# A change to a kernel

A Trainium2 kernel in Tile for eight cores. Each change is traced through the code before it is run; then its result is given, and at the end why.

## The inputs

From the reference program:

~~~python
D_MODEL = 2048
BATCH = 1
SEQ = 256
DEPTH = 2
N_A_LAYERS = DEPTH // 2
N_B_LAYERS = DEPTH - N_A_LAYERS
SSM_EXPAND = 2
D_INNER = SSM_EXPAND * D_MODEL
SSM_HEAD_DIM = 64
SSM_HEADS = D_INNER // SSM_HEAD_DIM
SSM_GROUPS = 8
SSM_HEADS_PER_GROUP = SSM_HEADS // SSM_GROUPS
SSM_STATE = 128
CONV_K = 4
SSD_CHUNK = 256
CONV_DIM = D_INNER + 2 * SSM_GROUPS * SSM_STATE
A_IN_DIM = D_INNER + CONV_DIM + SSM_HEADS
GNORM_GROUPS = SSM_GROUPS
ATT_HEADS = 16
ATT_HEAD_DIM = D_MODEL // ATT_HEADS
ATT_WIDTH = ATT_HEADS * ATT_HEAD_DIM
B_IN_DIM = 2 * ATT_WIDTH
KV_DIM = 2 * ATT_WIDTH
MOBA_BLOCK = 256
MOBA_TOPK = 3
Q_CHUNK = 32
ROPE_THETA = 10000.0
EPS = 1e-5
kernel_name = "yoco_mamba2_moba_hybrid"
_drawn_inputs = setup_float32
def setup_float32(seed: int = 0) -> dict:
    key = jax.random.key(0)
    ks = jax.random.split(key, 20)
    f32 = jnp.float32
    def nrm(k, shape, scale):
        return jax.random.normal(k, shape, f32) * scale
    def gain(k, shape):
        return 1.0 + 0.01 * jax.random.normal(k, shape, f32)
    dt = jnp.exp(jax.random.uniform(ks[5], (N_A_LAYERS, SSM_HEADS), f32)
                 * (math.log(0.1) - math.log(0.001)) + math.log(0.001))
    dt_bias = dt + jnp.log(-jnp.expm1(-dt))
    return {
        "x": jax.random.normal(ks[0], (BATCH, SEQ, D_MODEL), f32),
        "a_norm_g": gain(ks[1], (N_A_LAYERS, D_MODEL)),
        "a_w_in": nrm(ks[2], (N_A_LAYERS, D_MODEL, A_IN_DIM), D_MODEL ** -0.5),
        "a_conv_w": nrm(ks[3], (N_A_LAYERS, CONV_K, CONV_DIM), CONV_K ** -0.5),
        "a_conv_b": nrm(ks[4], (N_A_LAYERS, CONV_DIM), 0.01),
        "a_dt_bias": dt_bias,
        "a_A_log": jnp.log(jax.random.uniform(ks[6], (N_A_LAYERS, SSM_HEADS), f32, 1.0, 16.0)),
        "a_D": 1.0 + 0.1 * jax.random.normal(ks[7], (N_A_LAYERS, SSM_HEADS), f32),
        "a_gnorm_g": gain(ks[8], (N_A_LAYERS, D_INNER)),
        "a_w_out": nrm(ks[9], (N_A_LAYERS, D_INNER, D_MODEL), D_INNER ** -0.5),
        "kv_norm_g": gain(ks[10], (D_MODEL,)),
        "w_kv": nrm(ks[11], (D_MODEL, KV_DIM), D_MODEL ** -0.5),
        "b_norm_g": gain(ks[12], (N_B_LAYERS, D_MODEL)),
        "b_w_in": nrm(ks[13], (N_B_LAYERS, D_MODEL, B_IN_DIM), D_MODEL ** -0.5),
        "b_w_out": nrm(ks[14], (N_B_LAYERS, ATT_WIDTH, D_MODEL), ATT_WIDTH ** -0.5),
        "final_norm_g": gain(ks[15], (D_MODEL,)),
    }
def setup_float32(seed=0):
    import zlib
    import numpy as np
    out = dict(_drawn_inputs(seed))
    spreads = {}
    factors = {'a_norm_g': 5.022,
     'a_conv_b': 5.757,
     'a_gnorm_g': 7.993,
     'kv_norm_g': 8.0,
     'b_norm_g': 8.0,
     'final_norm_g': 166.176,
     'a_D': 12.813}
    for name, (base, spread) in spreads.items():
        noise = np.random.default_rng([zlib.crc32(name.encode()), seed]).standard_normal(out[name].shape)
        drawn = base * np.exp(spread * noise) if base else spread * noise
        out[name] = __import__('jax').numpy.asarray(drawn.astype(out[name].dtype))
    for name, factor in factors.items():
        out[name] = (out[name] * factor).astype(out[name].dtype)
    return out
def setup_inputs():
    return {k: jnp.asarray(v).astype(jnp.bfloat16) for k, v in setup_float32(0).items()}
~~~

## The kernel

This version passes the check below.

~~~python
from contextlib import ExitStack
import numpy as np
import ml_dtypes
import concourse.bass as bass
from concourse import mybir
BF = mybir.dt.bfloat16
F = mybir.dt.float32
H = mybir.dt.float16
AL = mybir.AluOpType
AF = mybir.ActivationFunctionType
AX = mybir.AxisListType
GROUPS = [list(range(8))]
EPS = 1e-5
def input_shard_spec():
    return {
        "a_w_out": (None, None, ("core_a", "core_b", "hbm")),
        "b_w_out": (None, None, ("core_a", "core_b", "hbm")),
        "final_norm_g": (("core_a", "core_b", "hbm"),),
        "a_gnorm_g": (None, ("core_a", "core_b", "hbm")),
        "a_D": (None, ("core_a", "core_b", "hbm")),
        "a_dt_bias": (None, ("core_a", "core_b", "hbm")),
        "a_A_log": (None, ("core_a", "core_b", "hbm")),
    }
def _consts():
    ident = np.eye(128, dtype=np.float32)
    t = np.arange(128)
    up = (t[:, None] <= t[None, :]).astype(np.float32)
    u01 = np.concatenate([up, np.ones((128, 128), np.float32)], axis=1)
    low = (t[:, None] > t[None, :]).astype(np.float32)
    inv = 10000.0 ** (-np.arange(0, 128, 2, dtype=np.float64) / 128)
    ang = np.arange(256, dtype=np.float64)[:, None] * inv[None, :]
    cos, sin = np.cos(ang), np.sin(ang)
    cosf = cos.reshape(2, 128, 64)
    sinf = np.concatenate([-sin, sin], axis=1).reshape(2, 128, 128)
    cb = np.concatenate([u01, low], axis=1)
    ch = np.concatenate([cosf[0], cosf[1], sinf[0], sinf[1]], axis=1)
    return ident.astype(ml_dtypes.bfloat16), cb.astype(ml_dtypes.bfloat16), ch.astype(np.float16)
def kernel(tc, ins, outs):
    nc = tc.nc
    out = outs[0]
    ib_np, cb_np, ch_np = _consts()
    c_ib = nc.inline_tensor(ib_np, name="c_ib")
    c_bf = nc.inline_tensor(cb_np, name="c_bf")
    c_h = nc.inline_tensor(ch_np, name="c_h")
    x = ins["x"][0]
    w_in = ins["a_w_in"][0]
    ET = mybir.EngineType
    with tc.sbuf_pool(name="sb", bufs=1) as sb, \
            tc.psum_pool(name="pb", bufs=4) as pb, tc.psum_pool(name="pt", bufs=2) as pt, \
            tc.psum_pool(name="pm", bufs=2) as pm, ExitStack() as es:
        esa = es.enter_context(ExitStack())
        sa = esa.enter_context(tc.sbuf_pool(name="sa", bufs=1))
        wk = esa.enter_context(tc.sbuf_pool(name="wka", bufs=2))
        def S(name, shape, dt=BF, tag=None):
            return sb.tile(shape, dt, name=name, tag=tag or name)
        def SA(name, shape, dt=BF):
            return sa.tile(shape, dt, name=name)
        xs_in = SA("x_tok", [128, 2, 2048])
        idb = S("idb", [128, 128])
        cbt = S("cbt", [128, 384])
        mneg = S("mneg", [128, 128])
        cht = S("cht", [128, 384], H)
        idh = S("idh", [128, 128], H)
        maskt = S("maskt", [128, 128], H)
        rowa = SA("rowa", [16, 128])
        rows = SA("rows", [5, 768])
        rowk = SA("rowk", [36, 128])
        wx = [S("wx%d" % i, [128, 4, 512], tag="w%d" % i) for i in range(4)]
        wz = [S("wzk%d" % i, [128, 4, 512], tag="wz%d" % i) for i in range(4)]
        wbc = [S("wbc%d" % b, [128, 16, 128], tag="bc%d" % b) for b in range(2)]
        wd = SA("wd", [128, 16, 8])
        wo = S("wo", [128, 32, 256])
        wq0 = [S("wq0%d" % i, [128, 8, 256]) for i in range(4)]
        xown = S("xown", [128, 2, 256])
        fg = S("fg", [128, 256])
        par = S("par", [128, 3, 8])
        Y = [S("Y%d" % i, [128, 8, 256], H) for i in range(4)]
        RG = [S("RG%d" % h, [128, 8, 1], F) for h in range(2)]
        X = [S("X0", [128, 2, 8, 128], H), S("X1", [128, 8, 256], H)]
        QX = [S("QX%d" % h, [128, 8, 256], H) for h in range(2)]
        SS = [S("SS%d" % h, [128, 8, 1], F) for h in range(2)]
        O = [S("O%d" % i, [128, 8, 128], H) for i in range(4)]
        FN = [S("FN%d" % i, [128, 2, 8, 65], F) for i in range(2)]
        cc = es.enter_context(tc.collective(replica_groups=GROUPS, sems=14,
                                            shared_outs=[t[:] for t in Y + RG + X + SS + O + FN]))
        es.enter_context(tc.manual_schedule(engines={ET.PE, ET.Activation, ET.DVE, ET.SP, ET.Pool}))
        semi = [0]
        pend = []
        def allgather(dst, src, more=False):
            if pend:
                s, inc, dsts = pend.pop()
            else:
                s, inc, dsts = cc.sems[semi[0]], 0, []
                semi[0] += 1
            inc += cc.remote_dma_broadcast_einops(dst, src, remote_sem=s, repeat="R p f -> S p R f")
            dsts = dsts + [dst]
            if more:
                pend.append((s, inc, dsts))
            else:
                cc.wait_inc(s, inc, acquire=dsts)
        XC = ((0, 512), (512, 1024), (1024, 1536), (1536, 2048))
        pidp = nc.gpsimd.partition_id()
        nc.scalar.dma_start(out=idb[:], in_=c_ib[:, :])
        nc.scalar.preload_act_table_set("natural_log_exp_and_others")
        for a, b in XC:
            nc.sync.dma_start(out=xs_in[:, :, a:b], in_=x[:, a:b].rearrange("(h p) c -> p h c", p=128))
            if a == 0:
                nc.sync.dma_start(out=rowa[:], in_=ins["a_norm_g"][0].rearrange("(k c) -> k c", c=128))
        pid = nc.sync.partition_id()
        dum = S("dum", [128, 512])
        nc.vector.memset(dum[:], 0.0)
        cw = ins["a_conv_w"][0]
        cbias = ins["a_conv_b"]
        nc.gpsimd.dma_start(out=rows[0:4, 512:768].rearrange("t (a c) -> t a c", a=2),
                            in_=cw[:, 4096:6144].rearrange("t (a g c) -> t a g c", a=2, g=8)[:, :, bass.ds(pidp, 1), :].rearrange("t a g c -> t a (g c)"))
        nc.gpsimd.dma_start(out=rows[4:5, 512:768].rearrange("t (a c) -> t a c", a=2),
                            in_=cbias[:, 4096:6144].rearrange("t (a g c) -> t a g c", a=2, g=8)[:, :, bass.ds(pidp, 1), :].rearrange("t a g c -> t a (g c)"))
        nc.gpsimd.dma_start(out=rows[0:4, 0:512], in_=cw[:, bass.ds(pidp * 512, 512)])
        nc.gpsimd.dma_start(out=rows[4:5, 0:512], in_=cbias[:, bass.ds(pidp * 512, 512)])
        nc.gpsimd.dma_start(out=par[:, 2], in_=ins["a_D"][0:1, :].broadcast_to([128, 8]))
        nc.gpsimd.dma_start(out=rowk[32:36, :], in_=ins["a_gnorm_g"][0].rearrange("(k c) -> k c", c=128))
        nc.gpsimd.dma_start(out=rowk[0:16, :], in_=ins["kv_norm_g"].rearrange("(k c) -> k c", c=128))
        nc.gpsimd.dma_start(out=rowk[16:32, :], in_=ins["b_norm_g"][0].rearrange("(k c) -> k c", c=128))
        nc.gpsimd.tensor_copy(idh[:], idb[:])
        nc.gpsimd.tensor_copy(xown[:], xs_in[:, :, bass.ds(pidp * 256, 256)])
        def wld(dst, src):
            nc.sync.dma_start(out=dst, in_=src.rearrange("(k p) c -> p k c", p=128))
        def ld_x(k, a, b):
            wld(wx[k][:, :, a:b], w_in[k * 512:k * 512 + 512, bass.ds(pid * 512 + (4096 + a), b - a)])
        ld_x(0, 0, 256)
        ld_x(0, 256, 512)
        nc.sync.dma_start(out=par[:, 0], in_=ins["a_dt_bias"][0:1, :].broadcast_to([128, 8]))
        nc.sync.dma_start(out=par[:, 1], in_=ins["a_A_log"][0:1, :].broadcast_to([128, 8]))
        ld_x(1, 0, 256)
        ld_x(1, 256, 512)
        wld(wd[:], w_in[:, bass.ds(pid * 8 + 10240, 8)])
        ld_x(2, 0, 512)
        nc.sync.dma_start(out=cbt[:], in_=c_bf[:, :])
        ld_x(3, 0, 512)
        wld(wbc[0][:], w_in[:, bass.ds(pid * 128 + 8192, 128)])
        wld(wbc[1][:], w_in[:, bass.ds(pid * 128 + 9216, 128)])
        nc.sync.dma_start(out=cht[:], in_=c_h[:, :])
        for k in range(0, 16, 4):
            wld(wz[k // 4][:], w_in[k * 128:k * 128 + 512, bass.ds(pid * 512, 512)])
        wot = ins["a_w_out"][0]
        for k in range(0, 32, 16):
            wld(wo[:, k:k + 16], wot[k * 128:k * 128 + 2048, :])
        wkv = ins["w_kv"]
        bwi = ins["b_w_in"][0]
        wld(wq0[2][:], wkv[0:1024, bass.ds(pid * 256, 256)])
        ident = idb[:]
        u01 = cbt[:, 0:256]
        low = cbt[:, 256:384]
        identh = idh[:]
        mask = maskt[:]
        cosf = [cht[:, 0:64], cht[:, 64:128]]
        sinf = [cht[:, 128:256], cht[:, 256:384]]
        ones = S("ones", [128, 1])
        nc.vector.memset(ones[:], 1.0)
        nhalf = S("nhalf", [128, 2], F)
        nc.vector.memset(nhalf[:], -0.5)
        ub = SA("ub", [128, 6, 260], H)
        nc.vector.memset(ub[:, :, 0:4], 0.0)
        def warm(n):
            for _ in range(n):
                pw = pm.tile([128, 512], F, name="pw", tag="m")
                nc.tensor.matmul(pw[:], lhsT=dum[:, 0:128], rhs=dum[:], start=True, stop=True)
        warm(5)
        ga = SA("ga", [128, 16], F)
        pga = pt.tile([128, 512], BF, name="pga", tag="tr")
        nc.tensor.transpose(pga[:, 0:16], rowa[:], ident[0:16, 0:16])
        nc.vector.tensor_scalar(ga[:], pga[:, 0:16], 2.0 ** -4, None, op0=AL.mult)
        ssx = S("ssx", [128, 2, 4], F)
        hT = SA("hT", [128, 16, 256], H)
        hTs = SA("hTs", [128, 16, 256], H)
        def sumsq(c, h, eng):
            a, b = XC[c]
            jk = wk.tile([128, 512], BF, name="jk", tag="jk%d" % eng)
            xd = xs_in[:, h, a:b]
            if eng == 0:
                nc.scalar.activation(jk[:], xd, AF.Square, accum_out=ssx[:, h, c:c + 1])
            else:
                nc.vector.scalar_tensor_tensor(jk[:], xd, 1.0, xd, op0=AL.mult, op1=AL.mult, accum_out=ssx[:, h, c:c + 1])
        for kk in range(8):
            pool, tag = ((pb, "big"), (pb, "big"), (pt, "tr"), (pm, "m"))[kk // 2]
            ph = pool.tile([128, 2, 256], BF, name="ph", tag=tag)
            for i in range(2):
                k = kk * 2 + i
                for h in range(2):
                    nc.tensor.transpose(ph[:, i, h * 128:(h + 1) * 128], xs_in[:, h, k * 128:(k + 1) * 128], ident)
            if kk % 2 == 0:
                nc.vector.tensor_tensor(hT[:, 2 * kk:2 * kk + 2], ph[:], ga[:, 2 * kk:2 * kk + 2].unsqueeze(2).broadcast_to([128, 2, 256]), op=AL.mult)
            else:
                for i in range(2):
                    k = kk * 2 + i
                    nc.scalar.activation(hT[:, k], ph[:, i], AF.Copy, scale=ga[:, k:k + 1])
                if kk < 4:
                    sumsq(kk // 2, 0, 0)
                    sumsq(kk // 2, 1, 1)
        for c in (2, 3):
            sumsq(c, 0, 0)
            sumsq(c, 1, 1)
        msx = S("msx", [128, 2], F)
        nc.vector.tensor_reduce(msx[:], ssx[:], axis=AX.X, op=AL.add)
        msy = S("msy", [128, 2], F)
        nc.vector.tensor_scalar(msy[:], msx[:], 2.0 ** -8 / 2048, EPS * 2.0 ** -8, op0=AL.mult, op1=AL.add)
        rx = S("rx", [128, 2], F)
        nc.gpsimd.tensor_tensor(rx[:], msy[:], nhalf[:], op=AL.pow)
        pxs = {}
        def proj_xs(j, k0, k1):
            if k0 == 0:
                pxs[j] = pb.tile([128, 256], F, name="pxs", tag="big")
            for k in range(k0, k1):
                nc.tensor.matmul(pxs[j][:], lhsT=wx[k // 4][:, k % 4, j * 128:(j + 1) * 128], rhs=hT[:, k],
                                 start=(k == 0), stop=(k == 15))
        for j in range(4):
            proj_xs(j, 0, 4)
        aneg = S("aneg", [128, 8], F)
        nc.scalar.activation(aneg[:], par[:, 1], AF.Exp)
        for j in range(2):
            proj_xs(j, 4, 8)
        for j in range(2, 4):
            proj_xs(j, 4, 8)
        pcv = pm.tile([128, 160], BF, name="pcv", tag="m")
        for j in range(6):
            nc.tensor.transpose(pcv[:, j * 16:j * 16 + 5], rows[:, j * 128:(j + 1) * 128], ident[0:5, 0:5])
        nc.tensor.transpose(pcv[:, 96:132], rowk[:], ident[0:36, 0:36])
        cvec2 = S("cvec2", [128, 4], F)
        gsrc = S("gsrc", [128, 2, 16], F)
        cvec = SA("cvec", [128, 6, 5], F)
        nc.vector.tensor_copy(cvec[:], pcv[:, 0:96].rearrange("p (j t) -> p j t", j=6)[:, :, 0:5])
        nc.vector.tensor_copy(gsrc[:].rearrange("p a b -> p (a b)"), pcv[:, 96:128])
        nc.vector.tensor_scalar(cvec2[:], pcv[:, 128:132], 2.0 ** -10, None, op0=AL.mult)
        pdt = pm.tile([128, 512], F, name="pdt", tag="m")
        for k in range(16):
            for h in range(2):
                nc.tensor.matmul(pdt[:, h * 8:h * 8 + 8], lhsT=hT[:, k, h * 128:(h + 1) * 128], rhs=wd[:, k],
                                 start=(k == 0 and h == 0), stop=(k == 15), skip_group_check=True)
        rx16 = S("rx16", [128, 2], H)
        nc.vector.tensor_copy(rx16[:], rx[:])
        prb = pm.tile([128, 512], F, name="prb", tag="m")
        for h in range(2):
            nc.tensor.matmul(prb[:, h * 128:(h + 1) * 128], lhsT=rx16[:, h:h + 1].broadcast_to([128, 128]), rhs=ident,
                             start=(h == 0), stop=True, skip_group_check=True)
        rbc = S("rbc", [128, 256], H)
        nc.scalar.copy(rbc[:], prb[:, 0:256])
        def scale_h(q):
            nc.vector.tensor_tensor(hTs[:, 4 * q:4 * q + 4], hT[:, 4 * q:4 * q + 4], rbc[:].unsqueeze(1).broadcast_to([128, 4, 256]), op=AL.mult)
        pbc = [pt.tile([128, 256], F, name="pbc", tag="tr") for _ in range(2)]
        def proj_b(b, k0, k1):
            for k in range(k0, k1):
                nc.tensor.matmul(pbc[b][:], lhsT=wbc[b][:, k], rhs=hTs[:, k], start=(k == 0), stop=(k == 15))
        for j in range(4):
            proj_xs(j, 8, 12)
        for j in range(4):
            proj_xs(j, 12, 16)
        G = S("G", [128, 2, 16, 128])
        def gain_rows(c, a, b):
            nc.scalar.copy(G[:, c, a:b], gsrc[:, c, a:b].unsqueeze(2).broadcast_to([128, b - a, 128]))
        dcv = SA("dcv", [128, 2, 4, 128])
        dts = S("dts", [128, 2, 8], F)
        for h in range(2):
            nc.vector.scalar_tensor_tensor(dts[:, h], pdt[:, h * 8:h * 8 + 8], rx[:, h:h + 1], par[:, 0], op0=AL.mult, op1=AL.add)
        scale_h(0)
        dab = S("dab", [128, 2, 8], F)
        nc.scalar.activation(dab[:], dts[:], AF.Abs)
        dex = S("dex", [128, 2, 8], F)
        nc.scalar.activation(dex[:], dab[:], AF.Exp, scale=-1.0)
        dln = S("dln", [128, 2, 8], F)
        nc.scalar.activation(dln[:], dex[:], AF.Ln, bias=1.0)
        dt = S("dt", [128, 2, 8], F)
        nc.vector.scalar_tensor_tensor(dt[:], dts[:], 0.0, dln[:], op0=AL.max, op1=AL.add)
        av = S("av", [128, 2, 8])
        nc.vector.scalar_tensor_tensor(av[:], dt[:], -1.0, aneg[:].unsqueeze(1).broadcast_to([128, 2, 8]), op0=AL.mult, op1=AL.mult)
        La = SA("La", [128, 2, 8, 128])
        for q in range(4):
            eng = nc.vector if q < 2 else nc.gpsimd
            eng.tensor_tensor(La[:, :, 2 * q:2 * q + 2], low.unsqueeze(1).unsqueeze(1).broadcast_to([128, 2, 2, 128]),
                              av[:, :, 2 * q:2 * q + 2].unsqueeze(3).broadcast_to([128, 2, 2, 128]), op=AL.mult)
        for q in range(1, 4):
            scale_h(q)
        for t in range(4):
            nc.gpsimd.tensor_scalar(dcv[:, 0, t], ident, cvec[:, 5, t:t + 1], None, op0=AL.mult)
        for t in range(4):
            nc.gpsimd.tensor_scalar(dcv[:, 1, t], ident, cvec[:, 3, t:t + 1], None, op0=AL.mult)
        nc.gpsimd.tensor_scalar(maskt[:], cbt[:, 0:128], 2.0 ** -5, None, op0=AL.mult)
        dcol = S("dcol", [128, 4], F)
        dpar = par[:, 2].rearrange("p (j i) -> p j i", i=2)
        nc.gpsimd.tensor_scalar(dcol[0:64, :], dpar[0:64, :, 0], 2.0 ** -5, None, op0=AL.mult)
        nc.gpsimd.tensor_scalar(dcol[64:128, :], dpar[64:128, :, 1], 2.0 ** -5, None, op0=AL.mult)
        dD = SA("dD", [128, 4, 128], H)
        for j in range(4):
            nc.gpsimd.tensor_scalar(dD[:, j], ident, dcol[:, j:j + 1], None, op0=AL.mult)
        cx = SA("cx", [128, 6, 256], H)
        accs = {}
        def conv_dve(*tiles):
            for j in tiles:
                accs[j] = wk.tile([128, 256], H, name="cacc", tag="cacc%d" % j)
                nc.vector.tensor_scalar(accs[j][:], ub[:, j, 4:260], cvec[:, j, 3:4], cvec[:, j, 4:5], op0=AL.mult, op1=AL.add)
            for t in (2, 1, 0):
                for j in tiles:
                    nacc = wk.tile([128, 256], H, name="cacc", tag="cacc%d" % j)
                    nc.vector.scalar_tensor_tensor(nacc[:], ub[:, j, 1 + t:257 + t], cvec[:, j, t:t + 1], accs[j][:], op0=AL.mult, op1=AL.add)
                    accs[j] = nacc
        def silu_dve(j):
            nc.scalar.activation(cx[:, j], accs[j][:], AF.Silu)
        def conv_pe(j, d):
            pcn = pt.tile([128, 256], F, name="pcn", tag="tr")
            for t in (3, 2, 1, 0):
                nc.tensor.matmul(pcn[:], lhsT=dcv[:, d, t], rhs=ub[:, j, 1 + t:257 + t], start=(t == 3), stop=(t == 0))
            accs[j] = pcn
        def silu_pe(j):
            nc.scalar.activation(cx[:, j], accs[j][:], AF.Silu, bias=cvec[:, j, 4:5])
        ed = SA("ed", [128, 8, 3, 128], H)
        mt = ed
        def decay(r):
            pd = pm.tile([128, 512], F, name="pd", tag="m")
            nc.tensor.matmul(pd[:, 0:256], lhsT=La[:, 0, r], rhs=u01, start=True, stop=False, skip_group_check=True)
            nc.tensor.matmul(pd[:, 128:256], lhsT=av[:, 1, r:r + 1].broadcast_to([128, 128]), rhs=u01[:, 0:128],
                             start=False, stop=True, skip_group_check=True)
            nc.tensor.matmul(pd[:, 256:384], lhsT=La[:, 1, r], rhs=u01[:, 0:128], start=False, stop=True, skip_group_check=True)
            nc.scalar.activation(ed[:, r].rearrange("p a b -> p (a b)"), pd[:, 0:384], AF.Exp)
        cbx = {}
        def mixes(r, eng):
            eng.tensor_tensor(mt[:, r:r + 2], ed[:, r:r + 2], cbx["m"][:].unsqueeze(1).broadcast_to([128, 2, 3, 128]), op=AL.mult)
        xdt = SA("xdt", [128, 2, 8, 64], H)
        def xdt_pair(q):
            px = pt.tile([128, 2, 2, 128], H, name="px", tag="tr")
            for h in range(2):
                for i in range(2):
                    nc.tensor.transpose(px[:, h, i], cx[:, 2 * q + i, h * 128:(h + 1) * 128], identh)
            for h in range(2):
                nc.vector.tensor_tensor(xdt[:, h, 4 * q:4 * q + 4], px[:, h].rearrange("p j (i d) -> p (j i) d", i=2),
                                        dt[:, h, 4 * q:4 * q + 4].unsqueeze(2).broadcast_to([128, 4, 64]), op=AL.mult)
        def y_pair(h, q):
            blocks = [(0, 0)] if h == 0 else [(0, 1), (1, 2)]
            for i in range(2):
                j = 2 * q + i
                nc.tensor.matmul(py[h, q][:, i], lhsT=dD[:, j], rhs=cx[:, j, h * 128:(h + 1) * 128],
                                 start=(i == 0), stop=False, skip_group_check=True)
                for r in (2 * j, 2 * j + 1):
                    po = (r % 2) * 64
                    for n, (s, b) in enumerate(blocks):
                        nc.tensor.matmul(py[h, q][po:po + 64, i], lhsT=xdt[:, s, r], rhs=mt[:, r, b],
                                         start=False, stop=(n == len(blocks) - 1), skip_group_check=True)
        yg = [SA("yg%d" % h, [128, 4, 128], F) for h in range(2)]
        gate_sz = [[None, None], [None, None]]
        def gate_z(h, q):
            zp = pz[h, q][:]
            sz = wk.tile([128, 2, 128], H, name="sz", tag="sz%d" % q)
            nc.scalar.activation(sz[:], zp, AF.Silu)
            gate_sz[h][q] = sz
        def gate_y(h, q):
            yn = wk.tile([128, 2, 128], H, name="yn", tag="yn")
            for i in range(2):
                nc.vector.scalar_tensor_tensor(yn[:, i], py[h, q][:, i], cvec2[:, 2 * q + i:2 * q + i + 1], gate_sz[h][q][:, i],
                                               op0=AL.mult, op1=AL.mult)
            allgather(Y[2 * h + q][:], yn[:].rearrange("p a b -> p (a b)"), more=(q == 1))
            nc.vector.tensor_tensor(yg[h][:, 2 * q:2 * q + 2], py[h, q][:], gate_sz[h][q][:], op=AL.mult)
            sq = wk.tile([128, 2, 128], BF, name="sq", tag="sq%d" % q)
            nc.scalar.activation(sq[:], yg[h][:, 2 * q:2 * q + 2], AF.Square)
            return sq
        def gate_norm(h, sqs):
            pss = pm.tile([128, 512], F, name="pss", tag="m")
            for j in range(4):
                nc.tensor.matmul(pss[:, 0:1], lhsT=sqs[j // 2][:, j % 2], rhs=ones[:], start=(j == 0), stop=(j == 3))
            ms = wk.tile([128, 1], F, name="ms", tag="ms")
            nc.vector.tensor_scalar(ms[:], pss[:, 0:1], 2.0 ** -20 / 512, EPS * 2.0 ** -30, op0=AL.mult, op1=AL.add)
            rg = wk.tile([128, 1], F, name="rg", tag="rg")
            nc.gpsimd.tensor_tensor(rg[:], ms[:], nhalf[:, 0:1], op=AL.pow)
            allgather(RG[h][:], rg[:])
        py = {}
        pz = {}
        def proj_z(h, j, k0=0, k1=16):
            if j % 2 == 0 and k0 == 0:
                pz[h, j // 2] = pb.tile([128, 2, 128], F, name="pz", tag="big")
            for k in range(k0, k1):
                nc.tensor.matmul(pz[h, j // 2][:, j % 2], lhsT=wz[k // 4][:, k % 4, j * 128:(j + 1) * 128], rhs=hTs[:, k, h * 128:(h + 1) * 128],
                                 start=(k == 0 and j % 2 == 0), stop=(k == 15), skip_group_check=True)
        for j in range(4):
            nc.vector.tensor_tensor(ub[:, j, 4:260], pxs[j][:], rbc[:], op=AL.mult)
        decay(0)
        decay(1)
        proj_b(0, 0, 8)
        decay(2)
        decay(3)
        proj_b(0, 8, 16)
        conv_dve(0, 1)
        nc.scalar.copy(ub[:, 4, 4:260], pbc[0][:])
        decay(4)
        decay(5)
        proj_b(1, 0, 4)
        decay(6)
        decay(7)
        nc.scalar.preload_act_table_set("silu_and_others")
        proj_b(1, 4, 16)
        conv_dve(4, 2)
        nc.scalar.copy(ub[:, 5, 4:260], pbc[1][:])
        for j in range(2):
            proj_z(0, j, 0, 4)
        conv_pe(5, 0)
        conv_pe(3, 1)
        silu_dve(0)
        silu_dve(4)
        silu_pe(5)
        silu_dve(1)
        silu_pe(3)
        silu_dve(2)
        gain_rows(0, 0, 8)
        wq1 = [S("wq1%d" % i, [128, 8, 256], tag="w%d" % i) for i in range(4)]
        def ld_vz(i):
            w, c0 = ((wkv, 2048), (bwi, 2048))[i // 2]
            k = (i % 2) * 8
            nc.gpsimd.dma_start(out=wq1[i][:], in_=w[k * 128:k * 128 + 1024, bass.ds(pidp * 256 + c0, 256)].rearrange("(k p) c -> p k c", p=128))
        def ld_k(i):
            nc.gpsimd.dma_start(out=wq0[2 + i][:], in_=wkv[i * 1024:i * 1024 + 1024, bass.ds(pidp * 256, 256)].rearrange("(k p) c -> p k c", p=128))
        def ld_wb(i):
            nc.gpsimd.dma_start(out=wb[i][:], in_=ins["b_w_out"][0, i * 1024:i * 1024 + 1024, :].rearrange("(k p) c -> p k c", p=128))
        def y_tile(h, q):
            py[h, q] = pb.tile([128, 2, 128], F, name="py", tag="big")
            y_pair(h, q)
        for j in range(2):
            proj_z(0, j, 4, 8)
        pcb = pm.tile([128, 512], F, name="pcb", tag="m")
        nc.tensor.matmul(pcb[:, 0:256], lhsT=cx[:, 4, 0:128], rhs=cx[:, 5], start=True, stop=True, skip_group_check=True)
        nc.tensor.matmul(pcb[:, 256:384], lhsT=cx[:, 4, 128:256], rhs=cx[:, 5, 128:256], start=False, stop=True, skip_group_check=True)
        cbm = SA("cbm", [128, 3, 128], H)
        nc.vector.tensor_tensor(cbm[:, 0], pcb[:, 0:128], mask, op=AL.mult)
        nc.vector.tensor_scalar(cbm[:, 1], pcb[:, 128:256], 2.0 ** -5, None, op0=AL.mult)
        cbx["m"] = cbm
        nc.vector.tensor_tensor(cbm[:, 2], pcb[:, 256:384], mask, op=AL.mult)
        mixes(0, nc.vector)
        mixes(2, nc.vector)
        mixes(4, nc.gpsimd)
        mixes(6, nc.gpsimd)
        mtmp = SA("mtmp", [128, 128])
        nc.gpsimd.tensor_tensor(mtmp[:], low, ident, op=AL.add)
        nc.gpsimd.tensor_scalar(mneg[:], mtmp[:], -1.0, 1e30, op0=AL.add, op1=AL.mult)
        proj_z(0, 2, 0, 8)
        for k0 in (8, 12):
            proj_z(0, 0, k0, k0 + 4)
            proj_z(0, 1, k0, k0 + 4)
        proj_z(0, 2, 8, 16)
        xdt_pair(0)
        proj_z(0, 3)
        gate_z(0, 0)
        y_tile(0, 0)
        xdt_pair(1)
        gain_rows(0, 8, 12)
        gate_z(0, 1)
        gain_rows(0, 12, 16)
        sq0 = gate_y(0, 0)
        proj_z(1, 0)
        y_tile(0, 1)
        sq1 = gate_y(0, 1)
        gain_rows(1, 0, 4)
        proj_z(1, 1)
        y_tile(1, 0)
        gate_norm(0, (sq0, sq1))
        ld_k(1)
        gate_z(1, 0)
        gain_rows(1, 4, 8)
        gain_rows(1, 8, 16)
        sq0 = gate_y(1, 0)
        proj_z(1, 2)
        proj_z(1, 3)
        gate_z(1, 1)
        y_tile(1, 1)
        sq1 = gate_y(1, 1)
        wb = [S("wb%d" % i, [128, 8, 256], tag="wz%d" % i) for i in range(2)]
        xn = S("xn", [128, 2, 256], H)
        acc = [S("acc%d" % i, [128, 256], F) for i in range(2)]
        pws = {}
        def w_group(h, r):
            w_mm(h, r)
            w_acc(h, r)
        def w_mm(h, r):
            pws[h, r] = pw = pb.tile([128, 256], F, name="pwo", tag="big")
            for j in range(4):
                nc.tensor.matmul(pw[:], lhsT=Y[2 * h + j // 2][:, r, (j % 2) * 128:(j % 2 + 1) * 128], rhs=wo[:, 4 * r + j],
                                 start=(j == 0), stop=(j == 3))
        def w_acc(h, r):
            pw = pws[h, r]
            c = RG[h][:, r]
            if r == 0:
                nc.vector.scalar_tensor_tensor(acc[0][:], pw[:], c, xown[:, h], op0=AL.mult, op1=AL.add)
            elif r == 1:
                nc.scalar.activation(acc[1][:], pw[:], AF.Copy, scale=c)
            else:
                a = acc[r % 2]
                nc.vector.scalar_tensor_tensor(a[:], pw[:], c, a[:], op0=AL.mult, op1=AL.add)
        def w_sum(h):
            nc.vector.tensor_tensor(xn[:, h], acc[0][:], acc[1][:], op=AL.add)
        def x_send(h):
            pxt = pt.tile([128, 2, 128], H, name="pxt", tag="tr")
            for ct in range(2):
                nc.tensor.transpose(pxt[:, ct], xn[:, h, ct * 128:(ct + 1) * 128], identh)
            g = wk.tile([128, 2, 128], H, name="gx", tag="gx")
            if h == 0:
                for ct in range(2):
                    nc.scalar.copy(g[:, ct], pxt[:, ct])
                    allgather(X[0][:, ct], g[:, ct])
            else:
                nc.scalar.copy(g[:], pxt[:])
                allgather(X[1][:], g[:].rearrange("p a b -> p (a b)"), more=True)
        def ss_send(h):
            sq = wk.tile([128, 256], BF, name="sqn", tag="sqn")
            ssp = wk.tile([128, 1], F, name="ssp", tag="ssp")
            nc.scalar.activation(sq[:], xn[:, h], AF.Square, accum_out=ssp[:])
            allgather(SS[h][:], ssp[:])
        KX = [S("KX%d" % h, [128, 8, 256], H, tag="bc%d" % h) for h in range(2)]
        def gain_x(h, c, i0=0, i1=4):
            for i in range(i0, i1):
                if h == 0:
                    nc.vector.tensor_tensor((KX, QX)[c][0][:, 2 * i:2 * i + 2].rearrange("p r (t n) -> p r t n", t=2),
                                            X[0][:, :, 2 * i:2 * i + 2].rearrange("p t r n -> p r t n"),
                                            G[:, c, 4 * i:4 * i + 4].rearrange("p (r t) n -> p r t n", t=2), op=AL.mult)
                    continue
                nc.vector.tensor_tensor((KX, QX)[c][h][:, 2 * i:2 * i + 2].rearrange("p a b -> p (a b)"),
                                        X[h][:, 2 * i:2 * i + 2].rearrange("p a b -> p (a b)"),
                                        G[:, c, 4 * i:4 * i + 4].rearrange("p a b -> p (a b)"), op=AL.mult)
        def gain_k0(t, i, act=False):
            out = KX[0][:, 4 * i:4 * i + 4, t * 128:(t + 1) * 128]
            if act:
                for r in range(4):
                    k = 8 * i + 2 * r + t
                    nc.scalar.activation(out[:, r], X[0][:, t, 4 * i + r], AF.Copy, scale=gsrc[:, 0, k:k + 1])
            else:
                nc.vector.tensor_tensor(out, X[0][:, t, 4 * i:4 * i + 4],
                                        G[:, 0].rearrange("p (r t) n -> p r t n", t=2)[:, 4 * i:4 * i + 4, t], op=AL.mult)
        for r in range(4):
            w_group(0, r)
        gate_norm(1, (sq0, sq1))
        nc.scalar.preload_act_table_set("exp_and_others")
        esa.close()
        wk = es.enter_context(tc.sbuf_pool(name="wkb", bufs=2, reuse_waits="tile"))
        def ld_q(i):
            nc.vector.memset(wq0[i][:, 0, 0:1], 0.0)
            wld(wq0[i][:], bwi[i * 1024:i * 1024 + 1024, bass.ds(pid * 256, 256)])
        w_group(0, 4)
        ld_q(0)
        for r in range(5, 8):
            w_group(0, r)
        w_sum(0)
        w_group(1, 0)
        w_mm(1, 1)
        x_send(0)
        w_acc(1, 1)
        ss_send(0)
        ld_vz(0)
        ld_vz(1)
        w_group(1, 2)
        ld_q(1)
        for r in range(3, 6):
            w_group(1, r)
        w_mm(1, 6)
        w_mm(1, 7)
        gain_k0(0, 0)
        gain_k0(0, 1)
        w_acc(1, 6)
        gain_k0(1, 0)
        gain_k0(1, 1, act=True)
        w_acc(1, 7)
        w_sum(1)
        KT = S("KT", [128, 2, 2, 128], H)
        V = S("V", [128, 2, 256], H)
        SC = 128 ** -0.5
        A = [{}, {}]
        def rn_chain(h):
            d = A[h]
            ssum = wk.tile([128, 1], F, name="ssum", tag="ssum")
            nc.vector.tensor_reduce(ssum[:], SS[h][:].rearrange("p a b -> p (a b)"), axis=AX.X, op=AL.add)
            msn = wk.tile([128, 1], F, name="msn", tag="msn")
            nc.vector.tensor_scalar(msn[:], ssum[:], 1.0 / 2048, EPS, op0=AL.mult, op1=AL.add)
            d["rn"] = rn = wk.tile([128, 1], F, name="rn", tag="rn")
            nc.gpsimd.tensor_tensor(rn[:], msn[:], nhalf[:, 0:1], op=AL.pow)
            d["pqk"] = {i: pb.tile([128, 256], F, name="pqk", tag="big") for i in (1, 0)}
            d["rq"] = {}
            d["pv"] = pb.tile([128, 256], F, name="pv", tag="big")
            d["pz"] = pb.tile([128, 256], F, name="pz2", tag="big")
        def rn_post(h):
            d = A[h]
            d["rnh"] = rnh = wk.tile([128, 1], F, name="rnh", tag="rnh")
            nc.vector.tensor_scalar(rnh[:], d["rn"][:], 0.5, None, op0=AL.mult)
            d["rn16"] = rn16 = wk.tile([128, 1], H, name="rn16", tag="rn16")
            nc.vector.tensor_copy(rn16[:], d["rn"][:])
        def rn_bcast(h):
            d = A[h]
            prn = pm.tile([128, 512], F, name="prn", tag="m")
            nc.tensor.matmul(prn[:, 0:128], lhsT=d["rn16"][:, 0:1].broadcast_to([128, 128]), rhs=identh, start=True, stop=True)
            d["rnb"] = rnb = wk.tile([128, 128], F, name="rnb", tag="rnb")
            nc.scalar.copy(rnb[:], prn[:, 0:128])
        def lx(t, k):
            return t[:, k // 2, (k % 2) * 128:(k % 2 + 1) * 128]
        def proj_qk(h, i):
            src = QX[h] if i == 0 else KX[h]
            ks = list(range(0, 16, 2)) + list(range(9, 16, 2)) + list(range(1, 8, 2)) if (h, i) == (0, 1) else range(16)
            for k in ks:
                nc.tensor.matmul(A[h]["pqk"][i][:], lhsT=lx(src, k), rhs=wq0[2 * i + k // 8][:, k % 8],
                                 start=(k == ks[0]), stop=(k == ks[-1]))
        def proj_v(h, k0=0, k1=16):
            for k in range(k0, k1):
                nc.tensor.matmul(A[h]["pv"][:], lhsT=lx(KX[h], k), rhs=wq1[k // 8][:, k % 8],
                                 start=(k == 0), stop=(k == 15), skip_group_check=True)
        def v_evac(h):
            nc.scalar.activation(V[:, h], A[h]["pv"][:], AF.Copy, scale=A[h]["rnh"][:, 0:1])
        def proj_zt(h, ct, k0=0, k1=16):
            for k in range(k0, k1):
                nc.tensor.matmul(A[h]["pz"][:, ct * 128:(ct + 1) * 128], lhsT=wq1[2 + k // 8][:, k % 8, ct * 128:(ct + 1) * 128],
                                 rhs=lx(QX[h], k), start=(k == 0 and ct == 0), stop=(k == 15), skip_group_check=True)
        def rope(h, i):
            d = A[h]
            qk = wk.tile([128, 2, 2, 64], H, name="qk", tag="qk%d" % i)
            nc.scalar.activation(qk[:].rearrange("p a b c -> p (a b c)"), d["pqk"][i][:], AF.Copy, scale=d["rn"][:, 0:1])
            ra = wk.tile([128, 2, 2, 64], H, name="ra", tag="ra%d" % i)
            rb = wk.tile([128, 2, 2, 64], H, name="rb", tag="rb%d" % i)
            cs = cosf[h].unsqueeze(1).unsqueeze(1).broadcast_to([128, 2, 2, 64])
            nc.vector.tensor_tensor(ra[:], qk[:], cs, op=AL.mult)
            for b in range(2):
                sn = sinf[h][:, b * 64:(b + 1) * 64].unsqueeze(1).broadcast_to([128, 2, 64])
                nc.vector.tensor_tensor(rb[:, :, b], qk[:, :, 1 - b], sn, op=AL.mult)
            d["rq"][i] = rq = wk.tile([128, 2, 128], H, name="rq", tag="rq%d" % i)
            nc.vector.tensor_tensor(rq[:].rearrange("p a c -> p (a c)"), ra[:].rearrange("p a b c -> p (a b c)"),
                                    rb[:].rearrange("p a b c -> p (a b c)"), op=AL.add)
        def qk_t(h, i):
            d = A[h]
            ptq = pt.tile([128, 2, 128], H, name="ptq", tag="tr")
            for hd in range(2):
                nc.tensor.transpose(ptq[:, hd], d["rq"][i][:, hd], identh)
            if i == 0:
                d["qT"] = qT = wk.tile([128, 2, 128], H, name="qT", tag="qT")
                nc.vector.tensor_copy(qT[:], ptq[:])
            else:
                nc.scalar.copy(KT[:, :, h], ptq[:])
        def zgate(h):
            d = A[h]
            d["zr"] = zr = wk.tile([128, 2, 128], H, name="zr2", tag="zr2")
            nc.vector.tensor_tensor(zr[:], d["pz"][:].rearrange("p (a b) -> p a b", a=2),
                                    d["rnb"][:].unsqueeze(1).broadcast_to([128, 2, 128]), op=AL.mult)
            d["th"] = th = wk.tile([128, 2, 128], H, name="zt2", tag="zt2")
            nc.scalar.activation(th[:], zr[:], AF.Tanh, scale=0.5)
        def zgate2(h):
            d = A[h]
            d["sz"] = sz = wk.tile([128, 2, 128], H, name="sz2", tag="sz2")
            nc.vector.scalar_tensor_tensor(sz[:], d["th"][:], 1.0, d["zr"][:], op0=AL.add, op1=AL.mult)
        def scores(h):
            d = A[h]
            n = (h + 1) * 128
            psc = [pm.tile([128, 256], F, name="psc", tag="m") for _ in range(2)]
            for hd in range(2):
                nc.tensor.matmul(psc[hd][:, 0:n], lhsT=d["qT"][:, hd], rhs=KT[:, hd].rearrange("p a b -> p (a b)")[:, 0:n],
                                 start=True, stop=False, skip_group_check=True)
                nc.tensor.matmul(psc[hd][:, n - 128:n], lhsT=ident, rhs=mneg, start=False, stop=True, skip_group_check=True)
            mx = wk.tile([128, 2], F, name="mx", tag="mx")
            nmx = wk.tile([128, 2], F, name="nmx", tag="nmx")
            sm = wk.tile([128, 2], F, name="sm", tag="sm")
            rs = wk.tile([128, 2], F, name="rs", tag="rs")
            pe = wk.tile([128, 2, 256], H, name="pe", tag="pe")
            d["pn"] = pn = wk.tile([128, 2, 256], H, name="pn", tag="pn")
            for hd in range(2):
                nc.vector.tensor_reduce(mx[:, hd:hd + 1], psc[hd][:, 0:n], axis=AX.X, op=AL.max)
                nc.vector.tensor_scalar(nmx[:, hd:hd + 1], mx[:, hd:hd + 1], -SC, None, op0=AL.mult)
                nc.scalar.activation(pe[:, hd, 0:n], psc[hd][:, 0:n], AF.Exp, bias=nmx[:, hd:hd + 1], scale=SC,
                                     accum_out=sm[:, hd:hd + 1])
            for hd in range(2):
                nc.vector.reciprocal(rs[:, hd:hd + 1], sm[:, hd:hd + 1])
                nc.vector.tensor_scalar(pn[:, hd, 0:n], pe[:, hd, 0:n], rs[:, hd:hd + 1], None, op0=AL.mult)
        def pv_t(h):
            d = A[h]
            n = (h + 1) * 128
            d["pT"] = pT = wk.tile([128, 2, 256], H, name="pT", tag="pT")
            for hd in range(2):
                ptp = pt.tile([128, 256], H, name="ptp", tag="tr")
                for b in range(h + 1):
                    nc.tensor.transpose(ptp[:, b * 128:(b + 1) * 128], d["pn"][:, hd, b * 128:(b + 1) * 128], identh)
                if hd == 0:
                    nc.vector.tensor_copy(pT[:, hd, 0:n], ptp[:, 0:n])
                else:
                    nc.scalar.copy(pT[:, hd, 0:n], ptp[:, 0:n])
        def pv_o(h):
            d = A[h]
            pT = d["pT"]
            for hd in range(2):
                poo = pm.tile([128, 128], F, name="poo", tag="m")
                for b in range(h + 1):
                    nc.tensor.matmul(poo[:], lhsT=V[:, b, hd * 128:(hd + 1) * 128], rhs=pT[:, hd, b * 128:(b + 1) * 128],
                                     start=(b == 0), stop=(b == h))
                oT = wk.tile([128, 128], H, name="oT", tag="oT%d" % hd)
                nc.vector.tensor_tensor(oT[:], poo[:], d["sz"][:, hd], op=AL.mult)
                allgather(O[2 * h + hd][:], oT[:])
        def b_res(h):
            A[h]["pf"] = [pb.tile([128, 128], F, name="pf", tag="big") for _ in range(2)]
            for c in range(2):
                nc.tensor.matmul(A[h]["pf"][c][:], lhsT=identh, rhs=xn[:, h, c * 128:(c + 1) * 128], start=True, stop=False)
        def b_out(h, hd, c):
            for r in range(8):
                k = 2 * r + hd
                nc.tensor.matmul(A[h]["pf"][c][:], lhsT=O[2 * h + hd][:, r], rhs=wb[k // 8][:, k % 8, c * 128:(c + 1) * 128],
                                 start=False, stop=(hd == 1 and r == 7))
        def b_send(h, c):
            pf = A[h]["pf"][c]
            sqf = wk.tile([128, 128], BF, name="sqf", tag="sqf%d" % c)
            pay = wk.tile([128, 65], F, name="pay", tag="pay%d" % c)
            nc.vector.scalar_tensor_tensor(pay[:, 0:64].bitcast(H), pf[:], 2.0 ** -7, fg[:, c * 128:(c + 1) * 128], op0=AL.mult, op1=AL.mult)
            nc.scalar.activation(sqf[:], pf[:], AF.Square, accum_out=pay[:, 64:65])
            if c == 0:
                A[h]["fsem"] = cc.sems[semi[0]]
                semi[0] += 1
                A[h]["finc"] = 0
            A[h]["finc"] += cc.remote_dma_broadcast_einops(FN[h][:, c], pay[:], remote_sem=A[h]["fsem"], repeat="R p f -> S p R f")
            if c == 1:
                cc.wait_inc(A[h]["fsem"], A[h]["finc"], acquire=[FN[h][:]])
        ceps = S("ceps", [128, 2], F)
        nc.gpsimd.memset(ceps[:, 0:1], EPS)
        nc.gpsimd.memset(ceps[:, 1:2], 7 * float(np.log(2.0)))
        def final(h):
            fs = wk.tile([128, 1], F, name="fs", tag="fs")
            fl = wk.tile([128, 1], F, name="fl", tag="fl")
            rf = wk.tile([128, 1], F, name="rf", tag="rf")
            nc.vector.tensor_reduce(fs[:], FN[h][:, :, :, 64:65].rearrange("p c a b -> p (c a b)"), axis=AX.X, op=AL.add)
            nc.scalar.activation(fl[:], fs[:], AF.Ln, bias=ceps[:, 0:1], scale=1.0 / 2048)
            nc.scalar.activation(rf[:], fl[:], AF.Exp, bias=ceps[:, 1:2], scale=-0.5)
            fo = wk.tile([128, 8, 2, 128], BF, name="fo", tag="fo")
            for a, b, eng in (((0, 8, nc.sync),), ((0, 2, nc.sync), (2, 5, nc.scalar), (5, 8, nc.sync)))[h]:
                nc.vector.tensor_scalar(fo[:, a:b, 0], FN[h][:, 0, a:b, 0:64].bitcast(H), rf[:, 0:1], None, op0=AL.mult)
                if h == 0:
                    nc.scalar.activation(fo[:, a:b, 1], FN[h][:, 1, a:b, 0:64].bitcast(H), AF.Copy, scale=rf[:, 0:1])
                else:
                    nc.vector.tensor_scalar(fo[:, a:b, 1], FN[h][:, 1, a:b, 0:64].bitcast(H), rf[:, 0:1], None, op0=AL.mult)
                eng.dma_start(out=out[0, h * 128:(h + 1) * 128, a * 256:b * 256],
                              in_=fo[:, a:b].rearrange("p a b c -> p (a b c)"))
        rn_chain(0)
        proj_qk(0, 1)
        x_send(1)
        ss_send(1)
        ld_vz(2)
        ld_vz(3)
        gain_x(0, 1)
        rn_post(0)
        rope(0, 1)
        proj_qk(0, 0)
        rope(0, 0)
        rn_bcast(0)
        qk_t(0, 1)
        gain_x(1, 0)
        rn_chain(1)
        for i in range(2):
            ld_wb(i)
        nc.gpsimd.dma_start(out=fg[:], in_=ins["final_norm_g"].rearrange("(a c) -> a c", a=1).broadcast_to([128, 256]))
        proj_v(0)
        v_evac(0)
        qk_t(0, 0)
        gain_x(1, 1)
        rn_post(1)
        proj_qk(1, 1)
        scores(0)
        proj_zt(0, 0)
        proj_zt(0, 1)
        zgate(0)
        pv_t(0)
        rn_bcast(1)
        zgate2(0)
        rope(1, 1)
        proj_qk(1, 0)
        pv_o(0)
        rope(1, 0)
        proj_zt(1, 0)
        qk_t(1, 1)
        proj_zt(1, 1, 0, 10)
        qk_t(1, 0)
        proj_zt(1, 1, 10, 16)
        zgate(1)
        scores(1)
        zgate2(1)
        proj_v(1)
        v_evac(1)
        b_res(0)
        pv_t(1)
        b_out(0, 0, 0)
        pv_o(1)
        nc.scalar.preload_act_table_set("natural_log_exp_and_others")
        b_out(0, 0, 1)
        b_out(0, 1, 0)
        b_out(0, 1, 1)
        b_send(0, 0)
        b_send(0, 1)
        b_res(1)
        warm(3)
        b_out(1, 0, 0)
        b_out(1, 0, 1)
        b_out(1, 1, 0)
        b_out(1, 1, 1)
        b_send(1, 0)
        b_send(1, 1)
        final(0)
        final(1)
~~~

## The check

Each version is built for the chip and then run in the instruction-level simulator with its race detector on. The run must end, and the outputs must be finite and agree with the reference within bounds. A version can fail by a data race, a semaphore race, a deadlock, NaN or inf, wrong values, a read of memory that it has not written, or a refusal by the build. The simulator fills memory that was never written with NaN and refuses most reads of bytes that still belong to an earlier tile. Tile gives a tile its slot at its first write; tiles of one tag take their slots in the order in which the code first writes them, while other ready work may be reordered; a deadlock over slots is found when the kernel is built.

## Change 1, to the kernel above

~~~diff
--- before.py
+++ after.py
@@ -161,6 +161,10 @@
         nc.vector.memset(nhalf[:], -0.5)
         ub = SA("ub", [128, 6, 260], H)
         nc.vector.memset(ub[:, :, 0:4], 0.0)
+        ceps = S("ceps", [128, 3], F)
+        nc.vector.memset(ceps[:, 0:1], EPS)
+        nc.vector.memset(ceps[:, 1:2], 7 * float(np.log(2.0)))
+        nc.vector.memset(ceps[:, 2:3], EPS / 8)
         def warm(n):
             for _ in range(n):
                 pw = pm.tile([128, 512], F, name="pw", tag="m")
@@ -561,17 +565,16 @@
         gain_k0(1, 0)
         gain_k0(1, 1, act=True)
         w_acc(1, 7)
-        w_sum(1)
         KT = S("KT", [128, 2, 2, 128], H)
         V = S("V", [128, 2, 256], H)
         SC = 128 ** -0.5
         A = [{}, {}]
         def rn_chain(h):
             d = A[h]
-            ssum = wk.tile([128, 1], F, name="ssum", tag="ssum")
-            nc.vector.tensor_reduce(ssum[:], SS[h][:].rearrange("p a b -> p (a b)"), axis=AX.X, op=AL.add)
+            mjk = wk.tile([128, 8], F, name="mjk", tag="mjk")
             msn = wk.tile([128, 1], F, name="msn", tag="msn")
-            nc.vector.tensor_scalar(msn[:], ssum[:], 1.0 / 2048, EPS, op0=AL.mult, op1=AL.add)
+            nc.scalar.activation(mjk[:], SS[h][:].rearrange("p a b -> p (a b)"), AF.Identity, bias=ceps[:, 2:3], scale=1.0 / 2048,
+                                 accum_out=msn[:])
             d["rn"] = rn = wk.tile([128, 1], F, name="rn", tag="rn")
             nc.gpsimd.tensor_tensor(rn[:], msn[:], nhalf[:, 0:1], op=AL.pow)
             d["pqk"] = {i: pb.tile([128, 256], F, name="pqk", tag="big") for i in (1, 0)}
@@ -643,7 +646,7 @@
             d = A[h]
             d["sz"] = sz = wk.tile([128, 2, 128], H, name="sz2", tag="sz2")
             nc.vector.scalar_tensor_tensor(sz[:], d["th"][:], 1.0, d["zr"][:], op0=AL.add, op1=AL.mult)
-        def scores(h):
+        def scores(h, mid=None):
             d = A[h]
             n = (h + 1) * 128
             psc = [pm.tile([128, 256], F, name="psc", tag="m") for _ in range(2)]
@@ -662,6 +665,8 @@
                 nc.vector.tensor_scalar(nmx[:, hd:hd + 1], mx[:, hd:hd + 1], -SC, None, op0=AL.mult)
                 nc.scalar.activation(pe[:, hd, 0:n], psc[hd][:, 0:n], AF.Exp, bias=nmx[:, hd:hd + 1], scale=SC,
                                      accum_out=sm[:, hd:hd + 1])
+            if mid:
+                mid()
             for hd in range(2):
                 nc.vector.reciprocal(rs[:, hd:hd + 1], sm[:, hd:hd + 1])
                 nc.vector.tensor_scalar(pn[:, hd, 0:n], pe[:, hd, 0:n], rs[:, hd:hd + 1], None, op0=AL.mult)
@@ -701,8 +706,8 @@
             pf = A[h]["pf"][c]
             sqf = wk.tile([128, 128], BF, name="sqf", tag="sqf%d" % c)
             pay = wk.tile([128, 65], F, name="pay", tag="pay%d" % c)
-            nc.vector.scalar_tensor_tensor(pay[:, 0:64].bitcast(H), pf[:], 2.0 ** -7, fg[:, c * 128:(c + 1) * 128], op0=AL.mult, op1=AL.mult)
-            nc.scalar.activation(sqf[:], pf[:], AF.Square, accum_out=pay[:, 64:65])
+            nc.vector.scalar_tensor_tensor(pay[:, 1:65].bitcast(H), pf[:], 2.0 ** -7, fg[:, c * 128:(c + 1) * 128], op0=AL.mult, op1=AL.mult)
+            nc.scalar.activation(sqf[:], pf[:], AF.Square, accum_out=pay[:, 0:1])
             if c == 0:
                 A[h]["fsem"] = cc.sems[semi[0]]
                 semi[0] += 1
@@ -710,32 +715,32 @@
             A[h]["finc"] += cc.remote_dma_broadcast_einops(FN[h][:, c], pay[:], remote_sem=A[h]["fsem"], repeat="R p f -> S p R f")
             if c == 1:
                 cc.wait_inc(A[h]["fsem"], A[h]["finc"], acquire=[FN[h][:]])
-        ceps = S("ceps", [128, 2], F)
-        nc.gpsimd.memset(ceps[:, 0:1], EPS)
-        nc.gpsimd.memset(ceps[:, 1:2], 7 * float(np.log(2.0)))
-        def final(h):
+        def final_r(h):
             fs = wk.tile([128, 1], F, name="fs", tag="fs")
             fl = wk.tile([128, 1], F, name="fl", tag="fl")
-            rf = wk.tile([128, 1], F, name="rf", tag="rf")
-            nc.vector.tensor_reduce(fs[:], FN[h][:, :, :, 64:65].rearrange("p c a b -> p (c a b)"), axis=AX.X, op=AL.add)
+            A[h]["rf"] = rf = wk.tile([128, 1], F, name="rf", tag="rf")
+            nc.vector.tensor_reduce(fs[:], FN[h][:, :, :, 0:1].rearrange("p c a b -> p (c a b)"),
+                                    axis=AX.X, op=AL.add)
+            yield
             nc.scalar.activation(fl[:], fs[:], AF.Ln, bias=ceps[:, 0:1], scale=1.0 / 2048)
             nc.scalar.activation(rf[:], fl[:], AF.Exp, bias=ceps[:, 1:2], scale=-0.5)
+            yield
+        def final_o(h):
+            rf = A[h]["rf"]
             fo = wk.tile([128, 8, 2, 128], BF, name="fo", tag="fo")
-            for a, b, eng in (((0, 8, nc.sync),), ((0, 2, nc.sync), (2, 5, nc.scalar), (5, 8, nc.sync)))[h]:
-                nc.vector.tensor_scalar(fo[:, a:b, 0], FN[h][:, 0, a:b, 0:64].bitcast(H), rf[:, 0:1], None, op0=AL.mult)
-                if h == 0:
-                    nc.scalar.activation(fo[:, a:b, 1], FN[h][:, 1, a:b, 0:64].bitcast(H), AF.Copy, scale=rf[:, 0:1])
-                else:
-                    nc.vector.tensor_scalar(fo[:, a:b, 1], FN[h][:, 1, a:b, 0:64].bitcast(H), rf[:, 0:1], None, op0=AL.mult)
+            for a, b, eng in (((0, 4, nc.sync), (4, 8, nc.sync)), ((0, 2, nc.sync), (2, 5, nc.scalar), (5, 8, nc.sync)))[h]:
+                nc.vector.tensor_scalar(fo[:, a:b].rearrange("p r c n -> p c r n"), FN[h][:, :, a:b, 1:65].bitcast(H), rf[:, 0:1], None, op0=AL.mult)
                 eng.dma_start(out=out[0, h * 128:(h + 1) * 128, a * 256:b * 256],
                               in_=fo[:, a:b].rearrange("p a b c -> p (a b c)"))
         rn_chain(0)
+        gain_x(0, 1, 0, 1)
+        w_sum(1)
         proj_qk(0, 1)
         x_send(1)
         ss_send(1)
         ld_vz(2)
         ld_vz(3)
-        gain_x(0, 1)
+        gain_x(0, 1, 1, 4)
         rn_post(0)
         rope(0, 1)
         proj_qk(0, 0)
@@ -766,11 +771,10 @@
         rope(1, 0)
         proj_zt(1, 0)
         qk_t(1, 1)
-        proj_zt(1, 1, 0, 10)
+        proj_zt(1, 1, 0, 5)
         qk_t(1, 0)
-        proj_zt(1, 1, 10, 16)
-        zgate(1)
-        scores(1)
+        proj_zt(1, 1, 5, 16)
+        scores(1, lambda: zgate(1))
         zgate2(1)
         proj_v(1)
         v_evac(1)
@@ -791,6 +795,11 @@
         b_out(1, 1, 0)
         b_out(1, 1, 1)
         b_send(1, 0)
+        f0, f1 = final_r(0), final_r(1)
+        next(f0)
         b_send(1, 1)
-        final(0)
-        final(1)
+        next(f0)
+        final_o(0)
+        next(f1)
+        next(f1)
+        final_o(1)
~~~

### Trace

1. The hunks in order.
 - `ceps` becomes [128, 3], written by VectorE early; the new column 2 holds EPS / 8.
 - `w_sum(1)` leaves its place after `w_acc(1, 7)`. `rn_chain` replaces a reduce and a tensor_scalar with one `AF.Identity` activation (new tag `mjk`; tag `ssum` gone).
 - `scores` gains a `mid` callback.
 - `b_send` moves the payload to `pay[:, 1:65]` and the sum to `pay[:, 0:1]`.
 - `final` splits into generator `final_r` and `final_o`; the Pool memsets of `ceps` go.
 - At the tail of the chain, `gain_x(0, 1)` splits 0..1 and 1..4 around `w_sum(1)`, `x_send(1)` and `ss_send(1)`.
 - `proj_zt(1, 1)` is cut at 5 instead of 10; `zgate(1)` moves inside `scores(1)`.
 - The final calls interleave with `b_send(1, 1)`.

2. `ceps`. Is every column written before it is read? The three `nc.vector.memset` lines write columns 0, 1 and 2 directly after `ub`'s memset. Readers are `ceps[:, 2:3]` in `rn_chain`, and columns 0 and 1 in `final_r`, all later in the text and all on ScalarE, so Tile sees a cross-engine dependency through the tile. The pool `sb` is open throughout. Three floats are 12 bytes per partition against 8; the space is negligible.

3. `rn_chain` arithmetic. Old: sum of 8 values, times 1/2048, plus EPS. New: each element becomes s/2048 + EPS/8, and `accum_out=msn[:]` adds eight of them, giving sum/2048 + 8·EPS/8, the same value. Is EPS included in the accumulator? The Trainium skill's ScalarE table page says the accumulator adds the fp32 results along the free dimension, and the result follows the scale and bias step. Input `SS[h]` is [128, 8, 1] rearranged to [128, 8]; `mjk` is [128, 8] F. Shapes agree.

4. Is Identity legal under the active table set? The active set is then "exp_and_others". The Trainium skill's activation LUT page names identity among the cheap fillers that appear in every set. `bias` is a [128, 1] fp32 operand, which ScalarE takes. Space: `mjk` is 32 bytes twice, replacing `ssum`. Pool then reads `msn` through the pow, with the dependency on ScalarE instead of VectorE.

5. Engine order around `rn_chain(0)`. Can ScalarE block there for ever? Its new instruction needs SS[0] from all cores. Every core reaches `ss_send(0)` in the text before this point, and its sender needs `xn[:, 0]`, complete from `w_sum(0)`. The ScalarE work between, `gain_k0(1, 1, act=True)`, needs X[0], sent in `x_send(0)`, also earlier. For `rn_chain(1)`, SS[1] comes from `ss_send(1)`, whose Square is earlier on every ScalarE queue, while its input is `w_sum(1)`, which now also follows `gain_x(0, 1, 0, 1)`. No core waits on something that is behind its own wait.

6. `w_sum(1)` late. Who reads `xn[:, 1]` first? `x_send(1)` transposes it, after `proj_qk(0, 1)` on TensorE; the new `w_sum(1)` stands before that. `acc` is not rewritten between. `proj_qk(0, 1)` reads KX[0] and `wq0[2..3]`, not `xn`. The pb slots: `pqk` needs banks released by the `w_acc(1, ...)` evacuations, all already in the text before `rn_chain(0)`.

7. `gain_x` split. With h=0, i=0 writes QX[0][:, 0:2], then i=1, 2, 3 write 2:4, 4:6 and 6:8. The union is all eight. `proj_qk(0, 0)`, the first reader, comes after the second call. G's rows 0..15 of c=1 were filled by the `gain_rows(1, ...)` calls.

8. `zgate(1)` inside `scores(1)`. Is a PSUM slot held too long? For h=1 the pb order of first writes is pqk(1), pqk(0), pz, pv. `pz` takes pv(0)'s slot, released by `v_evac(0)`; `pv` takes pz(0)'s, released by `zgate(0)`. `proj_v(1)` follows `scores(1)`. `b_res(0)` needs the slots of the two pqk tiles, released by the ropes. `b_res(1)` needs pz(1) and pv(1), read by `zgate(1)` and `v_evac(1)`, both earlier. Tag "m" has two slots, both for `psc`; `zgate` takes none. `d["th"]` and `d["zr"]` exist before `zgate2(1)`. On TensorE, `proj_zt(1, 1, 5, 16)` precedes the scores matmuls, so the tensor that `zgate` reads is finished work. Tanh and Exp share the set.

9. `proj_zt(1, 1, 0, 5)` and `(5, 16)` cover k=0..15 with stop at 15. `start=(k == 0 and ct == 0)` is false for ct=1, so its columns begin on bits that ct=0's start cleared. `qk_t(1, 0)` in between writes a `pt` tile, a different bank. The cut is arbitrary to the sum.

10. `pay` layout. `pay[:, 1:65].bitcast(H)` is 128 fp16 from byte 4 to 260; the sum occupies bytes 0 to 4. All 65 words are written before the broadcast, without overlap. The output is in SBUF, so PSUM's narrow-write rule is untouched; the offset of 4 is a multiple of 2.

11. Readers of `FN`. `final_r` reduces `FN[h][:, :, :, 0:1]`: strides c=520, a=65, and 8·65=520, so the grouped dimension has step 65 and count 16. `final_o` reads `FN[h][:, :, a:b, 1:65].bitcast(H)`, shape [128, 2, r, 128] with fp16 strides 1040, 130, 1 and offset 2+130a. Every reader and writer of the layout moved together. Output `fo[:, a:b].rearrange("p r c n -> p c r n")` has [128, 2, r, 128], strides 128, 256, 1. Are three free dims too many? The product that fills `La` already has VectorE input patterns 2×2×128 that do not merge, so the count is one this engine is given elsewhere; the Trainium skill describes operands as 4-D patterns. Column (r, c, n) lands at r·256 + c·128 + n, matching the out slice. Pieces 0..4 and 4..8 cover h=0; 0..2, 2..5 and 5..8 cover h=1.

12. Generators. `final_r(0), final_r(1)` runs nothing. First `next(f0)` emits the reduce of FN[0] between `b_send(1, 0)` and `b_send(1, 1)`. Could VectorE stall there and block the peers? FN[0] needs only `b_send(0, 0)` and `b_send(0, 1)` of every core, earlier on all queues, with the `wait_inc` for it issued at `b_send(0, 1)`. Second `next(f0)` emits Ln and Exp, sets nothing new (`A[0]["rf"]` was set in the first), then yields without StopIteration. f1's two calls come after `b_send(1, 1)`, where FN[1]'s `wait_inc` with the full count stands. Tags fs, fl, rf and fo have two buffers for two uses.

13. Weighing. Semaphore allocation order is unchanged, one per half for `fsem`, and the increments are the same. The riskiest new access is the VectorE read of FN[0] placed before `b_send(1, 1)`; the `cc.wait_inc(A[h]["fsem"], ..., acquire=[FN[h][:]])` of the first half closes it. The next riskiest is the Identity sum, closed by EPS / 8 over eight elements. No fault is met; the version is expected to build, run to the end and agree.

Verdict before the run: it passes the check (chance of passing: 92 in 100).

### Result

The version passed the check.

## Why change 1 passed

A near version produced NaN or inf:

~~~text
concourse.bass_interp.WorkerFailure: Worker process crashed during simulation: 1 (exit code 1), 2 (exit code 1), 4 (exit code 1), 5 (exit code 1)
Worker 1 raised bass_rust.NonfiniteError: pay_1429 has 1 nan elements, 0.006009615384615385%
(The other workers' errors are in this exception's `raised`, and on stderr.)
~~~

From that version to this one:

~~~diff
--- before.py
+++ after.py
@@ -81,5 +81,5 @@
         SS = [S("SS%d" % h, [128, 8, 1], F) for h in range(2)]
         O = [S("O%d" % i, [128, 8, 128], H) for i in range(4)]
-        FN = [S("FN%d" % i, [128, 2, 8, 130], H) for i in range(2)]
+        FN = [S("FN%d" % i, [128, 2, 8, 65], F) for i in range(2)]
         cc = es.enter_context(tc.collective(replica_groups=GROUPS, sems=14,
                                             shared_outs=[t[:] for t in Y + RG + X + SS + O + FN]))
@@ -706,7 +706,7 @@
             pf = A[h]["pf"][c]
             sqf = wk.tile([128, 128], BF, name="sqf", tag="sqf%d" % c)
-            pay = wk.tile([128, 130], H, name="pay", tag="pay%d" % c)
-            nc.vector.scalar_tensor_tensor(pay[:, 0:128], pf[:], 2.0 ** -7, fg[:, c * 128:(c + 1) * 128], op0=AL.mult, op1=AL.mult)
-            nc.scalar.activation(sqf[:], pf[:], AF.Square, accum_out=pay[:, 128:130].bitcast(F))
+            pay = wk.tile([128, 65], F, name="pay", tag="pay%d" % c)
+            nc.vector.scalar_tensor_tensor(pay[:, 1:65].bitcast(H), pf[:], 2.0 ** -7, fg[:, c * 128:(c + 1) * 128], op0=AL.mult, op1=AL.mult)
+            nc.scalar.activation(sqf[:], pf[:], AF.Square, accum_out=pay[:, 0:1])
             if c == 0:
                 A[h]["fsem"] = cc.sems[semi[0]]
@@ -720,5 +720,5 @@
             fl = wk.tile([128, 1], F, name="fl", tag="fl")
             A[h]["rf"] = rf = wk.tile([128, 1], F, name="rf", tag="rf")
-            nc.vector.tensor_reduce(fs[:], FN[h][:, :, :, 128:130].rearrange("p c a b -> p (c a) b").bitcast(F).rearrange("p a b -> p (a b)"),
+            nc.vector.tensor_reduce(fs[:], FN[h][:, :, :, 0:1].rearrange("p c a b -> p (c a b)"),
                                     axis=AX.X, op=AL.add)
             yield
@@ -730,5 +730,5 @@
             fo = wk.tile([128, 8, 2, 128], BF, name="fo", tag="fo")
             for a, b, eng in (((0, 4, nc.sync), (4, 8, nc.sync)), ((0, 2, nc.sync), (2, 5, nc.scalar), (5, 8, nc.sync)))[h]:
-                nc.vector.tensor_scalar(fo[:, a:b].rearrange("p r c n -> p c r n"), FN[h][:, :, a:b, 0:128], rf[:, 0:1], None, op0=AL.mult)
+                nc.vector.tensor_scalar(fo[:, a:b].rearrange("p r c n -> p c r n"), FN[h][:, :, a:b, 1:65].bitcast(H), rf[:, 0:1], None, op0=AL.mult)
                 eng.dma_start(out=out[0, h * 128:(h + 1) * 128, a * 256:b * 256],
                               in_=fo[:, a:b].rearrange("p a b c -> p (a b c)"))
~~~

The fragile place is `pay`, which packs fp16 values and one fp32 sum into a single tile. The near version declared it `wk.tile([128, 130], H, name="pay", ...)` and wrote the sum through `pay[:, 128:130].bitcast(F)`. Its message, "pay_1429 has 1 nan elements, 0.006009615384615385%", is one element in 16640 = 128 × 130, so the check read the tile as fp16, its declared dtype. One 16-bit half of a finite fp32 sum had all five fp16 exponent bits set, with a nonzero mantissa: the payload is computed in the same way in the version that passed, whose outputs are finite, so the NaN was not in the payload. The low half holds only mantissa bits, so any pattern can arise there; that only workers 1, 2, 4 and 5 are listed as crashed fits a fault that depends on data, though only worker 1's error is printed.

The line that prevents it is `pay = wk.tile([128, 65], F, name="pay", tag="pay%d" % c)`. The sum is then read as itself. Two packed fp16 values read as one fp32 are non-finite only if bits 14 to 7 of the upper value are all ones, and that value would already be an fp16 NaN. Finite payload therefore stays finite.

The deciding rule: the finiteness check follows the dtype of the view through which an instruction or a DMA reads the bytes, and the broadcast reads `pay[:]` with no bitcast, so in the tile's declared dtype. The change keeps F and only moves the sum to column 0 and the payload to `1:65`. The near bytes on a chip: not run.

The trace in hindsight. The forecast was right. Steps 10 and 11 decided the layout: bytes 0 to 4 and 4 to 260 fill the 65 words without overlap, and the readers use the same offsets, strides 520 and 65. Step 10 did not ask how a finiteness check reads a tile holding two dtypes, which is where the near version failed. The result settles, for the simulator, the Identity sum with EPS / 8, the late `w_sum(1)`, the three-dimension patterns of `final_o` and the FN[0] reduce placed before `b_send(1, 1)`.

To carry over. When a change packs fp32 and fp16 values into one tile through `bitcast`, check whether every bit pattern stays finite in the dtype of each view through which an instruction or a DMA reads it (the declared dtype where the read takes no bitcast): finite fp16 pairs read as fp32 do, while halves of an fp32 read as fp16 may not.
